# A change to a kernel

A Trainium2 kernel in raw Bass. Each change is traced through the code before it is run; then its result is given, and at the end why.

## The inputs

From the reference program:

~~~python
D_MODEL = 1024
BATCH = 1
SEQ = 256
DEPTH = 1
MEM_TOKENS = 256
EPS = 1e-6
MLA_HEADS = 8
MLA_NOPE = 64
MLA_ROPE = 32
MLA_V = 64
MLA_Q_RANK = 256
MLA_KV_RANK = 128
ROPE_BASE = 10000.0
Q_BLOCK = 128
HY_WIDTH = D_MODEL - MLA_HEADS * MLA_V
HY_ORDER = 2
HY_DIRS = 2
HY_BANDS = 16
HY_EMB = 1 + 2 * HY_BANDS
HY_FFN = 64
HY_TARGET = 1e-2
HY_FAST_PCT = 0.3
HY_SLOW_PCT = 1.5
OFF_Q = 0
OFF_KV = OFF_Q + MLA_Q_RANK
OFF_KR = OFF_KV + MLA_KV_RANK
OFF_HY = OFF_KR + MLA_ROPE
IN_COLS = OFF_HY + 3 * HY_WIDTH
MEM_HEADS = 4
MEM_HEAD_DIM = D_MODEL // MEM_HEADS
N_GROUPS = 4
EXPERTS_PER_GROUP = 8
TOP_K_IN_GROUP = 2
D_EXPERT = 256
D_MIX = D_MODEL
D_LRU = D_MIX // 2
D_ATTN = D_MIX - D_LRU
N_LRU_BLOCKS = 8
LRU_BLOCK = D_LRU // N_LRU_BLOCKS
CONV_WIDTH = 4
LRU_C = 8.0
N_HEADS = 8
HEAD_DIM = D_ATTN // N_HEADS
MOBA_BLOCK = 256
MOBA_TOPK = 3
Q_CHUNK = 32
REL_BUCKETS = 32
REL_MAX_DIST = 128
N_EXPERTS = N_GROUPS * EXPERTS_PER_GROUP
EXPERT_TOPK = 2
MOE_ROWS = 128
N_MOD = 6
def setup_inputs(seed=0):
    out = dict(first_inputs(seed))
    for name, value in second_inputs(seed + 1).items():
        if name != "x":
            out[name + "_2"] = value
    return out
def setup_inputs(seed=0):
    import zlib
    import numpy as np
    out = dict(_drawn_inputs(seed))
    spreads = {}
    factors = {'q_norm_g': 2.975,
     'hy_freq': 5.737,
     'attn_out_g': 3.166,
     'hy_out_g': 2.954,
     'cross_norm_g': 8.0,
     'mem_norm_g': 5.685,
     'ffn_norm_g': 3.702,
     'b_route_group': 7.656,
     'b_route_expert': 4.25,
     'final_norm_g': 20.798,
     'b_ada_2': 3.617,
     'conv_b_2': 8.0,
     'w_gate_a_2': 3.259,
     'b_gate_a_2': 64.0,
     'b_gate_x_2': 23.312,
     'rel_bias_2': 2.814,
     'norm_lru_g_2': 94.589,
     'norm_attn_g_2': 79.118,
     'ln1_b_2': 2.69,
     'b_router_group_2': 38.42,
     'b_router_expert_2': 60.756,
     'ln2_b_2': 2.76}
    for name, (base, spread) in spreads.items():
        noise = np.random.default_rng([zlib.crc32(name.encode()), seed]).standard_normal(out[name].shape)
        drawn = base * np.exp(spread * noise) if base else spread * noise
        out[name] = __import__('jax').numpy.asarray(drawn.astype(out[name].dtype))
    for name, factor in factors.items():
        out[name] = (out[name] * factor).astype(out[name].dtype)
    return out
~~~

## The kernel

This version passes the check below. Parts that the changes do not touch are left out, as marked.

~~~python
import itertools
from contextlib import ExitStack
import concourse.bass as bass
import numpy as np
from concourse import mybir
F32 = mybir.dt.float32
F32R = mybir.dt.float32r
I32 = mybir.dt.int32
ALU = mybir.AluOpType
ACT = mybir.ActivationFunctionType
AXX = mybir.AxisListType.X
P = 128
S = 256
D = 1024
KD = D // P
TT = S // P
H1, NOPE, ROPE, VD = 8, 64, 32, 64
# ... lines 18 to 29 left out
SORTED = NPAIR + PAD
NX = {b: NPAIR // w for b, w in WIN.items()}
XSTART, XEXPERT, XCOUNT, XRANK = NE, NE + 16, NE + 32, NE + 40
RING = 4
SLOT = 3 * KD * FE
# ... lines 35 to 50 left out
COL_AT, _n = {}, 0
for _name, _w in COLS:
    COL_AT[_name] = _n
    _n += _w
NCOL = _n
TABS = [("ident", P), ("stack", PAD), ("ones", P), ("tri", P), ("iota", NPAIR), ("g99", G), ("e99", EPG),
        ("negt", TT), ("ffold", 4), ("kcos", TT * ROPE), ("ksin", TT * ROPE), ("qtab", S)]
TAB_AT, _n = {}, 0
for _name, _w in TABS:
    TAB_AT[_name] = _n
    _n += _w
NTAB = _n
def _tables():
# ... lines 64 to 114 left out
    z = np.concatenate([(pos / S)[:, None], np.cos(za), -np.sin(za)], 1).T
    feat = np.zeros((P, S), f)
    feat[:EMB] = z[:, np.concatenate([p, [P], np.arange(S - 1, P, -1)])]
    n = np.arange(2 * S) - (S - 1)
    exact = BUCKETS // 2
    large = exact + (np.log(np.maximum(n, 1).astype(f) / f(exact)) / f(np.log(MAX_DIST / exact))
                     * f(BUCKETS - exact)).astype(np.int32)
    bucket = np.where(n < 0, BUCKETS, np.where(n < exact, n, np.minimum(large, BUCKETS - 1)))
    onehot = np.zeros((P, 2 * S), f)
    onehot[bucket, np.arange(2 * S)] = 1
# ... lines 125 to 133 stand in the diff
RUNG = [NE - 2, NE - 1]
MOE_AT = [UNITS1, UNITS1 + RUNG[0] + len(UNITS2)]
PLACE.update({n: UNITS1 + RUNG[0] + i for i, (n, _) in enumerate(UNITS2)})
GU = 2 * KD * FE
FEAT = S + 2 * FFN
STAGES = [("f1", 1, (1,)), ("hT", 4, (6, 7, 2, 4)), ("lat", 2, (3, 0)), ("f2", 1, (5,)), ("f3_0", 4, (1, 6, 7, 2)),
          ("f3_1", 4, (4, 3, 0, 5)), ("hy0", 2, (1, 6)), ("sp0", 5, (7, 2, 4, 3, 0)), ("sp1", 5, (2, 5, 3, 0, 7)),
          ("hy1", 2, (4, 5)), ("hyT0", 2, (1, 6)), ("latT", 2, (7, 0)), ("ada0", 1, (1,)), ("hy2", 2), ("hyT1", 2),
# ... lines 142 to 161 stand in the diff
STAGES += _moe_stages(1)
STAGES += [("ada10", 1, (1,))]
STAGES += [("uT", 4, (3, 4, 5, 6)), ("xl", 2, (7, 0)), ("adac11", 1, (2,)), ("aq", 2, (3, 4)),
           ("ga", 2, (5, 6)), ("gx", 2, (7, 0)), ("ak", 2, (1, 2)), ("g1r", 2, (3, 4))]
STAGES += [("yl", 2, (6, 7)), ("av", 2, (4, 5)), ("as0", 1, (0,)), ("as1", 1, (1,))]
for _h in range(H1):
    STAGES += [(f"aT{_h}", 1, (2,))] + ([(f"as{_h + 2}", 1, (_h % 2,))] if _h + 2 < H1 else [])
    STAGES += {0: [("lss", 1, (5,))], 1: [("wpa0", 2, (6, 7))], 4: [("wpa1", 2, (6, 7))],
               6: [("wpb0", 1, (1,)), ("wpb1", 2, (4, 5))], 7: [("asa", 1, (0,))]}.get(_h, [])
    STAGES += [(f"ap{_h // 2}", 1, ((3, 4, 5, 3)[_h // 2],))] if _h % 2 == 0 else []
STAGES += [("wpc0", 1, (2,)), ("ass", 1, (0,)), ("g2r", 2, (7, 3))]
STAGES += _moe_stages(2)
PLACE_AT, _n, _used = {}, 0, [0] * 8
BESIDE_ADA = (2, 3, 4, 5, 6, 7, 0)
_cycle = BESIDE_ADA
for _name, _w, *_at in STAGES:
    if _name == "zs1":
        _cycle, _n = tuple(range(8)), _b + 1
    for _j in range(_w):
        _b = _at[0][_j] if _at else _cycle[(_n + _j) % len(_cycle)]
        PLACE_AT[_name, _j] = (_b, _used[_b])
        _used[_b] += 1
    _n += 0 if _at else _w
# ... lines 185 to 194 stand in the diff
SPLIT = ["lat", "hy0", "hy1", "hy2", "mk0", "mk1", "mv0", "mv1", "wo0", "wo1", "mq0", "mq1", "mo0", "mo1",
         "win0", "win2", "win3", "win1", "win4", "wp0", "wp1"]
CHUNKS = KD // 2
PARTS = [(_s, _c) for _s in SPLIT[:-3] for _c in range(CHUNKS)] \
    + [(_s, _c) for _s, _c0 in (("win4", 0), ("wp0", 0), ("win4", 2), ("wp1", 0), ("wp0", 2), ("wp1", 2)) for _c in (_c0, _c0 + 1)]
SQUARES = [("x", 2), ("l", 4), ("m", 2), ("ao", 2), ("z", 2), ("c", 4), ("r", 4), ("f", 4)]
ROOTS = [(_t, 1) for _t in ("x", "lq", "lkv", "m", "ao", "z", "lru")]
MOMENTS = [(0, 1), (3, 0)]
DEVS = [("c", 0), ("c", 1), ("r", 0), ("r", 1), (0, 0), (0, 1), "f", "a", (1, 0), (1, 1), (2, 0), (2, 1), (3, 0), (3, 1)]
# ... lines 204 to 212 left out
def two_blocks(nc, A, out):
    ctx = ExitStack()
    with ctx:
# ... lines 216 to 234 left out
        with ExitStack() as again:
            def twice(name, shape):
                return again.enter_context(nc.sbuf_tensor(name, shape, F32))
            ring = twice("ring", [P, RING, SLOT])
# ... lines 239 to 241 left out
        rounded = {t.name: sb(t.name + "_r", shape, F32R)
                   for t, shape in ((ring, [P, RING, SLOT]), (HTf, [P, KD * S]), (XNf, [P, TT * D]), (arena, [P, AR]))}
        bank = [ctx.enter_context(nc.psum_tensor(f"bank{i}", [P, 512], F32)) for i in range(8)]
        bias_rows = nc.dram_tensor("bias_rows", (H1, 2 * S), F32, kind="Internal").ap()
# ... lines 246 to 259 left out
        def area(at, n):
            assert at + n <= AR
            return arena[:, at:at + n]
# ... lines 263 to 290 left out
        QT, KT = three(HTf[:, :], H1), three(XNf[:, :], H1)
# ... lines 292 to 296 left out
        at = 2 * KD * SORTED
        gu_sb = area(at, 512)
        expert_at = at
# ... lines 300 to 307 left out
        sel = three(area(at + 3584, 1024), TT)
        y_high, y_low, y_gated = area(at + 1024, 512), area(at + 1536, 512), area(KD * SORTED + NPAIR, 512)
        onto = {1: three(area(at + 2560, 512), 2), 2: three(area(KD * SORTED, 512), 2)}
        listed, listed_x = [area(at + 3072 + 64 * q, 64).rearrange("p (e c) -> p e c", c=2) for q in range(2)]
        hb_x = {b: three(area(at + 3456, 2 * w), 2) for b, w in WIN.items()}
        y_last, y_last_low = area(at + 5632, 512), area(at + 6144, 512)
        turn_x, cur = area(at + 3200, 64), three(area(at + 3296, 4), 2)
        ranked = {b: area(at + 4608, 512).rearrange("p (q g s) -> p q g s", q=4, s=w) for b, w in WIN.items()}
        pairs = area(at + 5120, 256).rearrange("p (q e c) -> p q e c", q=4, c=2)
        alpha = area(at + 5376, P)
# ... lines 318 to 320 left out
        oneh, relb, brow = area(at + 5632, 512), area(at + 5504, H1), area(at + 6144, 512)
        turned = area(0, S)
        route_at = at + 6656
# ... lines 324 to 327 left out
        BT = three(area(0, 3072), H1)
# ... lines 329 to 354 left out
        def ready(eng, stage, j=0):
            b, use = place(stage, j)
            eng.wait_ge(sem(f"bank_free{b}"), use + 1)
        def expert_banks(b):
            return [bank[i] for i in EXPERT[b]]
        def slot(i):
            return i % RING
        def arrived(eng, name):
            i = PLACE[name]
            eng.wait_ge(sem(f"slot_full{slot(i)}"), 16 * (i // RING + 1))
            return ring[:, slot(i), :]
        def vacated(sp, i):
# ... lines 367 to 369 left out
            for b, m in enumerate(MOE_AT):
# ... lines 371 to 373 left out
            name = next(n for n, q in PLACE.items() if q == prev)
            if name in ADA_DONE:
                sp.wait_ge(sem("ada_done"), ADA_DONE[name])
                return
            stage, j = LAST[name]
# ... lines 379 to 385 left out
        def part_at(name, c):
            cols = (dict(UNITS + UNITS2)[name]) // KD
            u = ring[:, slot(PLACE[name]), :]
# ... lines 389 to 397 left out
                        got(act, f"wpa{name[2]}", 1)
                    else:
                        act.wait_ge(sem("w_used"), 2 * SPLIT.index(name) + c - 1 - (name == "wp1"))
                if name in ("wp0", "wp1") and c >= 2:
                    act.wait_ge(sem("wp_gated"), 2 * int(name[2]) + c - 1)
                w, h = part_at(name, c)
                nc.scalar.activation(R(h), w, ACT.Copy).then_inc(sem("w_high"), 1)
        def low(dve, name, chunks):
            for c in chunks:
                dve.wait_ge(sem("w_high"), chunks_to(name, c))
# ... lines 408 to 414 stand in the diff
        ssq_o, rstd_o = stat(4), stat(4)
        ssq_c, rstd_c = stat(4), stat(2)
        ssq_r, rstd_r = stat(4), stat(2)
        ssq_f, sum_f, eps_f, dev_f, dev_u, scale_f = [stat(n) for n in (4, 2, 2, 2, 2, 2)]
        nmax, rsum, rinv = three(stat(16), H1), three(stat(16), H1), three(stat(16), H1)
        xmax, xsum, xinv = three(stat(8), XH), three(stat(8), XH), three(stat(8), XH)
        amax, asum, ainv = three(stat(16), H1), three(stat(16), H1), three(stat(16), H1)
        bn_ = [[stat(12) for _ in range(TT)] for _ in range(4)]
        mv_ = [three(stat(4), TT) for _ in range(4)]
# ... lines 424 to 427 left out
        sum_z, half_z, mean_z, ssq_z = [{at: bn_[at[0]][at[1]][:, q:q + 1] for at in MEANS} for q in (9, 8, 10, 11)]
# ... lines 429 to 449 left out
        mk8, tm8, mk8b = [{1: three(x1, NX[1]), 2: three(XNf[:, 512 * q:512 * q + NX[2] * NE], NX[2])}
                          for q, x1 in enumerate((area(KD * SORTED, 512), area(at + 3584, 512), area(at + 4096, 512)))]
        xst, xid, xrk = [{1: area(at + 5632 + q, 16), 2: XNf[:, 1536 + q:1552 + q]} for q in (0, 16, 32)]
# ... lines 453 to 461 left out
        def _(sp):
            def load(i, src, width):
                vacated(sp, i)
                sp.dma_start(ring[:, slot(i), 0:width], src).then_inc(sem(f"slot_full{slot(i)}"), 16)
            def experts(b):
                base = MOE_AT[b]
                w = W_MOE[b]
                if b == 0:
                    sp.wait_ge(sem("skip_z"), TT * ORDER)
                    for j in range(2):
# ... lines 472 to 478 stand in the diff
                first = 3 * RING
                ways = 2 - b
                def beside_ring(n, q):
                    e = RING + n % 2
                    sp.dma_start(outside[n][0][q], three(w[e, :, q * GU // 2:(q + 1) * GU // 2], 4)
                                 ).then_inc(sem(f"outside{n % 2}"), 16)
                def filled(stage, j=0):
                    k, use = place(stage, j)
                    sp.wait_ge(sem(f"bank_full{k}"), use + 1)
# ... lines 488 to 504 left out
                for e in range(RING + ways, first):
# ... lines 506 to 508 left out
                    sp.dma_start(ring[:, slot(base + q), 0:GU], w[e, :, 0:GU]).then_inc(sem(f"slot_full{slot(base + q)}"), 16)
                    sp.wait_ge(sem(f"down_done{b + 1}"), last_user + 1)
                    sp.dma_start(ring[:, slot(base + q), GU:SLOT], w[e, :, GU:SLOT]).then_inc(sem(f"slot_down{q}"), 16)
                with sp.Fori(first, NE - RING + 1, RING) as e0:
                    for r in range(RING):
                        q = (r - ways) % RING
                        s = slot(base + q)
                        src = w[bass.ds(e0 + r, 1)].rearrange("a p f -> p (a f)")
                        sp.wait_ge(sem(f"gu_done{b + 1}"), e0 + (r - RING + 1))
                        sp.dma_start(ring[:, s, 0:GU], src[:, 0:GU]).then_inc(sem(f"slot_full{s}"), 16)
                        sp.wait_ge(sem(f"down_done{b + 1}"), e0 + (r - RING + 1))
                        sp.dma_start(ring[:, s, GU:SLOT], src[:, GU:SLOT]).then_inc(sem(f"slot_down{q}"), 16)
                s = slot(base + 2 - 2 * b)
                sp.wait_ge(sem("routed"), b + 1)
                if b == 1:
# ... lines 524 to 526 left out
                    sp.dma_start(ring[:, slot(base + 3), 0:GU], src[:, 0:GU]).then_inc(sem(f"slot_full{slot(base + 3)}"), 16)
                    sp.wait_ge(sem("down_done2"), NE - RING + 1)
                    sp.dma_start(ring[:, slot(base + 3), GU:SLOT], src[:, GU:SLOT]).then_inc(sem("slot_down3"), 16)
                n = sp.value_load(tabi[0:1, XCOUNT:XCOUNT + 1], min_val=0, max_val=NX[b + 1] - 1)
                sp.wait_ge(sem(f"down_done{b + 1}"), NE - RING + 1 + b)
                with sp.If(n > 0):
                    with sp.Fori(0, n) as j:
                        e = sp.value_load(tabi[0:1, bass.ds(XEXPERT + b + j, 1)], min_val=0, max_val=NE - 1)
                        sp.wait_ge(sem(f"extra_down{b + 1}"), j + 1)
                        sp.dma_start(ring[:, s, :], w[bass.ds(e, 1)].rearrange("a p f -> p (a f)")
                                     ).then_inc(sem(f"extra_w{b + 1}"), 16)
                return n
            at = dict(UNITS)["filt"] - FEAT
# ... lines 540 to 543 left out
            sp.dma_start(ring[:, slot(0), at:at + FEAT], A["filt"][:, at:at + FEAT]).then_inc(sem("feat"), 16)
            load(PLACE["lat"], A["lat"], dict(UNITS)["lat"])
            sp.wait_ge(sem("tab"), 32)
            sp.dma_start(tab[:, P:NTAB], A["tab"][:, P:NTAB]).then_inc(sem("tab"), 16)
            sp.dma_start(ring[:, slot(0), 0:at], A["filt"][:, 0:at]).then_inc(sem(f"slot_full{slot(0)}"), 16)
            sp.dma_start(dft, A["dft"]).then_inc(sem("dft"), 16)
            early = ("hy0", "hy1", "ada0", "mla", "hy2")
            for name, width in [(n, dict(UNITS)[n]) for n in early] + UNITS[2 + len(early):]:
                load(PLACE[name], A[name], width)
# ... lines 553 to 556 left out
            for i, (name, width) in enumerate(UNITS2):
                if slot(MOE_AT[0] + RUNG[0] + i) == slot(MOE_AT[0] + 2) and i < RING:
# ... lines 559 to 568 left out
        def _(pe):
            mm, tr = nc.tensor.matmul, nc.tensor.transpose
            def occupy(stage, j, n, w=ident, x=T("iota")[:, 0:256]):
                b, use = place(stage, j)
                if use:
                    pe.wait_ge(sem(f"bank_free{b}"), use)
                for _ in range(n):
                    mm(bank[b][:, 0:256], w, x, start=True, stop=True)
# ... lines 577 to 615 left out
            def channel_out(stage, units, x, x_low, src):
                for u, name in enumerate(units):
# ... lines 618 to 635 left out
            fw = ring[:, slot(PLACE["filt"]), :]
# ... lines 637 to 639 left out
            occupy("hT", 0, 8, still[:, 0:P], still[:, P:P + 256])
# ... lines 641 to 678 left out
            def z_spectrum(n):
                for j, (m, src) in enumerate(zip(fwd, (zsum, zdiff, zdiff, zsum))):
# ... lines 681 to 683 left out
            def convolve(n):
                pe.wait_ge(sem("dft"), 16)
                pe.wait_ge(sem("product"), TT * (n + 1))
                for j, (m_r, f_r, m_i, f_i) in enumerate(((inv[0], 0, inv[1], 1), (inv[2], 1, inv[3], 0))):
# ... lines 688 to 691 left out
            def ada(i):
                first, end = ADA_SETS[i]
                w = three(arrived(pe, f"ada{i}")[:, 0:4096], KD)
                if i == first:
                    ada_bank[first] = take(pe, f"ada{first}")
                row = 6 - (i - first)
                for k in range(KD):
                    g = 32 * (k % 4)
                    last = mm(ada_bank[first][g:g + 32, :], cm[:, k, row:row + 32], w[:, k, :],
                              start=i == first and k < 4, stop=i == end - 1 and k >= 4)
                if i == end - 1:
                    full(last, f"ada{first}")
                else:
                    last.then_inc(sem("ada_done"), 1)
            def ada_col(i):
                first, end = ADA_SETS[i]
                n = end - first
                ready(pe, f"ada{first}")
                ps = take(pe, f"adac{i}")
                rows = stack.rearrange("p (h i) -> p h i", h=2)[:, :, 0:n] if n > 1 else ones[:, 0:1]
                w = 2 * n if n > 1 else 1
                for c in range(4):
                    last = mm(ps[:, w * c:w * c + w], ada_sum(i)[:, c * P:(c + 1) * P], rows, start=True, stop=True)
                full(last, f"adac{i}")
            pe.wait_ge(sem("tab"), 32)
            transposed("hT", XN, KD, "xn_x")
            occupy("lat", 0, 7, still[:, 0:P], still[:, P:P + 256])
# ... lines 719 to 729 left out
            for j, srcs in ((0, (lat[:, :, 0:P], lat[:, :, P:QR])), (1, (lat[:, :, QR:QR + KVR], krb))):
                ps = take(pe, "latT", j)
                for a, src in enumerate(srcs):
# ... lines 733 to 736 left out
            ada(0)
# ... lines 738 to 766 left out
            def mla_scores(h):
                ps = take(pe, f"sc{h}")
                for t in range(TT):
                    last = mm(ps[:, t * S:(t + 1) * S], QT[:, h, t * P:(t + 1) * P], KT[:, h, :], start=True, stop=True)
                full(last, f"sc{h}")
# ... lines 772 to 779 left out
            ada(1)
            z_spectrum(0)
            for t in range(TT):
                ready(pe, "uv", t)
            for h in range(H1):
                ready(pe, f"sc{h}")
                probs_T(f"pT{h}", prob[:, h % 2])
                if h + 2 < H1:
                    mla_scores(h + 2)
                if h < 5:
                    ada(h + 2)
# ... lines 791 to 797 stand in the diff
                    for kt in range(TT):
                        last = mm(ps[:, t * VD:(t + 1) * VD], probT[:, h % 2, kt, t * P:(t + 1) * P],
                                  V1[:, kt, h * VD:(h + 1) * VD], start=kt == 0, stop=kt == TT - 1)
                full(last, f"pv{h}")
                if h == 2:
                    convolve(0)
                if h == 5:
                    z_spectrum(1)
            transposed("memT", mem, KD, "xn_m")
            convolve(1)
            channel_out("mk", ["mk0", "mk1"], HT, low_x, banks_of("memT"))
            token_out("mv", ["mv0", "mv1"], HT, low_x, banks_of("memT"))
            for j in range(4):
                ps = take(pe, "mixT", j)
                src, c = (AO, 2 * j) if j < 2 else (Z, 2 * j - 4)
                for a in range(2):
                    for t in range(TT):
                        pe.wait_ge(sem("normed"), upto(NORMS, "ao_n" if j < 2 else "z_n", t))
                        to, part = ps[:, a * S + t * P:a * S + (t + 1) * P], src[:, t, (c + a) * P:(c + a + 1) * P]
# ... lines 817 to 826 stand in the diff
                ready(pe, "mk", h)
                ps = take(pe, f"xs{h}")
                for t in range(TT):
                    for k in range(2):
                        last = mm(ps[:, t * S:(t + 1) * S], QX[:, 2 * h + k, t * P:(t + 1) * P], KM[:, 2 * h + k, :],
                                  start=k == 0, stop=k == 1)
                full(last, f"xs{h}")
            x_scores(0)
            x_scores(1)
            occupy("xT0", 0, 3)
# ... lines 837 to 839 left out
            for h in range(XH):
                if h + 1 < XH:
                    x_turned(h)
                if h + 2 < XH:
                    x_scores(h + 2)
                ready(pe, f"xT{h}")
                ps = take(pe, f"xv{h}")
                for d in range(2):
                    if (h, d) == (XH - 2, 1):
                        x_turned(XH - 1)
                    for m in range(TT):
# ... lines 851 to 859 stand in the diff
                    full(mm(ps[:, :], ones, dg[:, 4 * j:4 * j + 4, :].rearrange("p a b -> p (a b)"),
                            start=True, stop=True), stage, j)
            def slot_lists(b, ps):
                for q in range(4):
                    last = mm(ps[:, 0:2 * NE], ranked[b][:, q].rearrange("p g s -> p (g s)"),
                              pairs[:, q].rearrange("p e c -> p (e c)"), start=q == 0, stop=q == 3)
                return last
            def moe(b):
                if b == 2:
                    pe.wait_ge(sem("diag2"), 1)
                    gate_row("g2r", diag2)
                    occupy("rT2", 0, 10)
                transposed(f"rT{b}", XN, KD, f"xn_r{b}")
                pe.wait_ge(sem("wr"), 16 * b)
                ps = take(pe, f"rt{b}")
                for k in range(KD):
                    ready(pe, f"rT{b}", k // 2)
                    g = 64 * (k % 2)
                    n = min(64, KD * (G + NE) - k * (G + NE))
                    last = mm(ps[g:g + n, 0:S], wr[:, b - 1, k * (G + NE):k * (G + NE) + n], HT[:, k, :],
                              start=k < 2, stop=k >= KD - 2)
                full(last, f"rt{b}")
                ps = take(pe, f"rl{b}")
                ready(pe, f"rt{b}")
                for t in range(TT):
# ... lines 885 to 892 stand in the diff
                def start_sum(js):
                    for j in js:
                        acc[j] = take(pe, f"sct{b}", j)
                        mm(acc[j][:, :], ident if b == 1 else alpha, X[:, j // 2, (j % 2) * 512:(j % 2 + 1) * 512],
                           start=True, stop=False)
                start_sum(range(3 if b == 1 else 4))
                occupy(f"cnt{b}", 0, 2)
                pe.wait_ge(sem("hot"), 2 * b - 1)
                ps = take(pe, f"cnt{b}")
                def token_places(out, more):
# ... lines 903 to 917 left out
                occupy(f"gx{b}", 0, 1 if b == 1 else 2)
                def gather(k, t):
                    for i, x in enumerate((xn_high, xn_low)):
# ... lines 921 to 937 left out
                def beside_first():
# ... lines 939 to 941 left out
                    if b == 1:
# ... lines 943 to 945 left out
                        full(mm(ps[0:H1, :], relb[0:BUCKETS + 1, :], oneh[0:BUCKETS + 1, :], start=True, stop=True), "bias")
# ... lines 947 to 1007 left out
                def gate_arrived(e, r):
# ... lines 1009 to 1014 left out
                    pe.wait_ge(sem(f"slot_full{slot(base + q)}"), (e - r) * (16 // RING) + 16 * (i // RING + 1))
                    return halves(ring[:, slot(base + q), :])
                def down_arrived(e, r):
# ... lines 1018 to 1024 left out
                    return ring[:, slot(base + q), GU:SLOT]
# ... lines 1026 to 1058 left out
                for e in range(unrolled):
                    step(e, e % RING, ({0: (0, 1), 1: (0,)}).get(e, ()))
# ... lines 1061 to 1071 left out
                with pe.If(n > 0):
                    with pe.Fori(0, n) as j:
                        w = ring[:, slot(base + 4 - 2 * b), :]
# ... lines 1075 to 1090 left out
            occupy("xl", 0, 4)
            ada(10)
            transposed("uT", XN, KD, "xn_u")
            ada(11)
            channel_out("xl", ["win0"], HT, low_x, banks_of("uT"))
            ada_col(11)
# ... lines 1097 to 1116 left out
            def first_scores(c):
                if c == 1:
# ... lines 1119 to 1122 left out
                    occupy("aT0", 0, 4)
# ... lines 1124 to 1159 left out
            def beside(h):
                if h == 0:
                    occupy("ap0", 0, 2)
# ... lines 1163 to 1169 left out
                elif h in (4, 5):
                    if h == 4:
                        occupy("ap2", 0, 2)
# ... lines 1173 to 1181 left out
            for h in range(H1):
# ... lines 1183 to 1187 left out
                if h + 2 < H1:
# ... lines 1189 to 1211 left out
        def _(act):
# ... lines 1213 to 1243 left out
            dec = ring[:, slot(PLACE["filt"]), 2048:4096]
# ... lines 1245 to 1281 left out
            def copies(stage, dsts):
                for j, dst in enumerate(dsts):
# ... lines 1284 to 1289 left out
            def ada_evac(i):
                stage = f"ada{ADA_SETS[i][0]}"
                ps = got(act, stage)
                free(A_(ada_sum(i), ps[:, :], ACT.Copy), stage)
# ... lines 1294 to 1346 left out
            def mla_exp(h):
                ps = got(act, f"sc{h}")
# ... lines 1349 to 1352 left out
                free(last, f"sc{h}")
            mla_exp(0)
            mla_exp(1)
            for h in range(H1):
                if h == 5:
                    ada_evac(6)
                ps = got(act, f"pT{h}")
                if h >= 2:
                    got(act, f"pv{h - 2}")
                free(A_(probT[:, h % 2, :, :], three(ps[:, :], TT), ACT.Copy), f"pT{h}")
                if h + 2 < H1:
                    mla_exp(h + 2)
                if h == 0:
                    act.wait_ge(sem("product"), TT)
                    act.dma_start(mem, A["mem"].rearrange("(t p) d -> p t d", p=P)).then_inc(sem("mem_in"), 16)
                if h == 4:
                    act.wait_ge(sem("mem_in"), 16)
                    act.wait_ge(sem("zed"), TT)
# ... lines 1371 to 1376 stand in the diff
            high(act, "mk0", (2, 3))
            act.wait_ge(sem("zed"), 2 * TT)
            squares("z", lambda t: Z[:, t, :], lambda t: junk[:, 0:HW], ssq_o[:, 2:4], lambda t: None)
            high(act, "mk1", (0, 1))
            channel_evac("mk", KM, 2, None)
            high(act, "mk1", (2, 3))
            high(act, "mv0", (0, 1))
            ps = got(act, "mk", 2)
            A_(KM[:, 4, :], ps[:, 0:S], ACT.Copy)
            free(A_(KM[:, 5, :], ps[:, S:2 * S], ACT.Copy), "mk", 2)
            for u in range(2):
                high(act, f"mv{u}", (2, 3))
                high(act, ("mv1", "wo0")[u], (0, 1))
                ps = got(act, "mv", 2 * u)
                free(A_(VM[:, 0, u * 512:(u + 1) * 512], ps[:, :], ACT.Copy), "mv", 2 * u)
            high_evac("mixT", HT, 4, lambda k: C("attn_out_g", k))
# ... lines 1393 to 1399 left out
                    act.wait_ge(sem("eps"), n)
                    act.wait_ge(sem("squares"), squared[0])
                    A_(dev[:, t:t + 1], sums[:, 2 + t:3 + t], ACT.Sqrt, scale=1.0 / D, bias=eps[:, t:t + 1]
                       ).then_inc(sem("dev"), 1)
            high(act, "wo0", (2, 3))
            high(act, "wo1", (0, 1, 2))
            for t in range(TT):
                half_squares("wo", 0, t, ssq_c)
            high(act, "wo1", (3,))
            act.wait_ge(sem("zeros"), 1)
# ... lines 1410 to 1416 stand in the diff
            channel_evac("mq", QX, 2, None)
            high(act, "mq1", (2, 3))
            ps = got(act, "mq", 2)
            A_(QX[:, 4, :], ps[:, 0:S], ACT.Copy)
            free(A_(QX[:, 5, :], ps[:, S:2 * S], ACT.Copy), "mq", 2)
            link(A_(idle, eps_2, ACT.Exp))
            def x_out(h):
                ps = got(act, f"xv{h}")
                A_(R(oT[:, 2 * h:2 * h + 2, :]), three(ps[:, :], 2), ACT.Copy).then_inc(sem("x_high"), 1)
            for h in range(XH):
# ... lines 1427 to 1441 left out
            high(act, "mo0", (0,))
# ... lines 1443 to 1445 left out
            high(act, "mo0", (1,))
            x_out(XH - 2)
            x_out(XH - 1)
            high(act, "mo0", (2, 3))
            high(act, "mo1", (0, 1, 2))
            for t in range(TT):
                half_squares("mo", 0, t, ssq_r)
            high(act, "mo1", (3,))
            link(A_(idle, eps_2, ACT.Sqrt))
            deviations("mo", ssq_r, eps_r, dev_r, 2)
            def moe(b):
                if b == 1:
                    gain, shift = (lambda k: C("ffn_norm_g", k)), None
                else:
                    gain, shift = (lambda k: mod[:, 32 + k:33 + k]), (lambda k: mod[:, 24 + k:25 + k])
                act.wait_ge(sem("normed"), upto(NORMS, f"xn_r{b}", 0))
                A_(R(xn_high[:, 0, :]), XN[:, 0, :], ACT.Copy).then_inc(sem("xn_high"), 1)
                if b == 2:
# ... lines 1464 to 1471 stand in the diff
                act.wait_ge(sem("logits"), 2 * b - 1)
                A_(ex2, m2, ACT.Exp).then_inc(sem("logit_exp"), 1)
                act.wait_ge(sem("logits"), 2 * b)
                A_(gex, cand4, ACT.Exp).then_inc(sem("logit_exp"), 1)
                for k in (0, 1, 2, 3, 4, 6) if b == 1 else range(0, KD, 2):
                    ps = got(act, f"gx{b}", k)
                    if shift is None:
                        last = A_(xsT[:, k, 0:NPAIR], ps[:, :], ACT.Copy, scale=gain(k))
                    else:
# ... lines 1481 to 1508 left out
                for e in range(RING):
# ... lines 1510 to 1514 left out
                    elif b == 1:
                        ps = got(act, "bias")
                        free(A_(brow[0:H1, :], ps[0:H1, :], ACT.Copy), "bias")
                        ready(act, "bias")
                        act.dma_start(bias_rows, brow[0:H1, :]).then_inc(sem("bias_out"), 16)
# ... lines 1520 to 1574 left out
            for o, nk in ((0, S), (S, P)):
                act.dma_start(BT[:, :, o:o + nk], bass.AP(bias_rows.tensor, P, [[1, P], [2 * S, H1], [1, nk]])
# ... lines 1577 to 1585 left out
            ada_evac(11)
# ... lines 1587 to 1645 left out
            for h in range(H1):
# ... lines 1647 to 1650 left out
                if h + 2 < H1:
# ... lines 1652 to 1705 left out
        def _(dve):
# ... lines 1707 to 1801 left out
            def modulation(i):
                ps = got(dve, f"adac{i}")
                first, end = ADA_SETS[i]
                n = end - first
                to, bias = [v.rearrange("p (i c) -> p c i", c=4) for v in (mod[:, 4 * first:4 * end], C("b_ada_2", 4 * first, 4 * n))]
                if n == 1:
                    free(V.tensor_tensor(to, three(ps[:, 0:4], 4), bias, ALU.add), f"adac{i}")
                    return
                parts = ps[:, 0:8 * n].rearrange("p (c h i) -> p c h i", c=4, h=2)
                link(V.tensor_tensor(to, parts[:, :, 0, :], bias, ALU.add))
                free(V.tensor_tensor(to, to, parts[:, :, 1, :], ALU.add), f"adac{i}")
# ... lines 1813 to 1907 left out
            V.tensor_copy(KT[64:128, :, :], latTb[64:128, 3:4, :].broadcast_to([64, H1, S])).then_inc(sem("k_rope"), 1)
# ... lines 1909 to 1938 left out
            def mla_max(h):
                ps = got(dve, f"sc{h}")
# ... lines 1941 to 1948 left out
            for h in range(H1):
                if h + 2 < H1:
                    mla_max(h + 2)
                ready(dve, f"sc{h}")
                link(V.reciprocal(rinv[:, h, :], rsum[:, h, :]))
                if h == 5:
                    modulation(6)
                ps = got(dve, f"pv{h}")
                free(V.tensor_tensor(AO[:, :, h * VD:(h + 1) * VD], three(ps[:, 0:TT * VD], TT),
                                     rinv[:, h, :].unsqueeze(2).broadcast_to([P, TT, VD]), ALU.mult), f"pv{h}")
# ... lines 1959 to 1965 left out
            low(dve, "mk0", (0, 1))
            low_evac("memT", HT, low_x, 4, lambda k: C("mem_norm_g", k))
            gated(1, lambda: low(dve, "mk0", (2,)))
            low(dve, "mk0", (3,))
            dve.wait_ge(sem("zed"), 2 * TT)
            normalised("ao", lambda t: AO[:, t, :], lambda t: AO[:, t, :], rstd_o, "ao_n")
            low(dve, "mk1", (0, 1))
            normalised("z", lambda t: Z[:, t, :], lambda t: Z[:, t, :], rstd_o[:, 2:4], "z_n")
            channel_evac("mk", KM, 2, None)
            low(dve, "mk1", (2, 3))
            low(dve, "mv0", (0, 1))
            channel_evac("mk", KM, 4, None, even=3)
            for u in range(2):
                low(dve, f"mv{u}", (2, 3))
                low(dve, ("mv1", "wo0")[u], (0, 1))
                ps = got(dve, "mv", 2 * u + 1)
                free(V.tensor_copy(VM[:, 1, u * 512:(u + 1) * 512], ps[:, :]), "mv", 2 * u + 1)
            low_evac("mixT", HT, low_m, 4, lambda k: C("attn_out_g", k))
# ... lines 1984 to 1993 left out
                    ps = got(dve, stage, j)
                    x = X[:, t, u * 512:(u + 1) * 512]
                    free(V.tensor_tensor(x, x, ps[:, :], ALU.add), stage, j)
            def scaled(tag, dev, rstd, done):
                for t in range(TT):
                    dve.wait_ge(sem("dev"), DEVS.index((tag, t)) + 1)
                    link(V.reciprocal(rstd[:, t:t + 1], dev[:, t:t + 1]))
                    V.tensor_scalar(XN[:, t, :], X[:, t, :], rstd[:, t:t + 1], None, ALU.mult).then_inc(sem("normed"), 1)
                norm_done(done)
# ... lines 2003 to 2009 stand in the diff
            low(dve, "mq1", (2, 3))
            channel_evac("mq", QX, 4, None, even=3)
            def x_max(h):
                ps = got(dve, f"xs{h}")
                link(V.reduce_max(xmax[:, h, :], three(ps[:, :], TT), AXX))
                V.tensor_scalar(xmax[:, h, :], xmax[:, h, :], -float(XHD ** -0.5), None, ALU.mult
                                ).then_inc(sem("x_max"), 1)
            def x_out(h):
                ps = got(dve, f"xv{h}")
# ... lines 2019 to 2033 left out
            low(dve, "mo0", (0, 1))
            x_out(XH - 2)
            x_out(XH - 1)
            residual("mo", ("mo0", "mo1"), "r", ssq_r, eps_r)
# ... lines 2038 to 2056 left out
            def moe(b):
# ... lines 2058 to 2063 left out
                channel_evac(f"rT{b}", HT, 4, gain, shift)
# ... lines 2065 to 2070 left out
                ps = got(dve, f"rl{b}")
# ... lines 2072 to 2074 left out
                free(V.tensor_tensor(L, lg, biasr[b - 1].unsqueeze(1).broadcast_to([P, TT, G + NE]), ALU.add), f"rl{b}")
                ready(dve, f"rl{b}")
# ... lines 2077 to 2089 left out
                                           ohg.unsqueeze(3).broadcast_to([P, TT, G, EPG]),
                                           oh.unsqueeze(2).broadcast_to([P, TT, G, EPG]), ALU.mult)
                link(V.tensor_tensor(cand8, oh1, oh2, ALU.add))
                outer(M12, cand8).then_inc(sem("hot"), 1)
                dve.wait_ge(sem("hot"), 2 * b - 1)
                for t in range(TT):
                    last = V.tensor_tensor_scan(ahead_of[:, t, 1:NE + 1], M12[:, t, :], zero32, 0.0, ALU.add, ALU.add)
                last.then_inc(sem("hot"), 1)
                V.tensor_tensor(m2, i2, m1, ALU.subtract).then_inc(sem("logits"), 1)
                V.tensor_tensor(cand4, lgg, gmx.unsqueeze(2).broadcast_to([P, TT, G]), ALU.subtract
# ... lines 2100 to 2107 stand in the diff
                free(of_tokens(got(dve, f"cnt{b}")), f"cnt{b}")
                ready(dve, f"cnt{b}")
                link(V.reduce_sum(pos_both, prod4.rearrange("p k t e -> p (k t) e"), AXX))
                iota = T("iota")
                for t in range(TT):
                    link(V.tensor_scalar(R(sel[:, t, :]), iota, pos1[:, t:t + 1], None, ALU.is_equal))
                    V.scalar_tensor_tensor(out=R(sel[:, t, :]), in0=iota, scalar=pos2[:, t:t + 1], in1=R(sel[:, t, :]),
                                           op0=ALU.is_equal, op1=ALU.add).then_inc(sem(f"sel{b}"), 1)
                dve.wait_ge(sem("logit_exp"), 2 * b - 1)
                dve.wait_ge(sem("logit_exp"), 2 * b)
# ... lines 2118 to 2134 left out
                def sorted_part(k, ps, cols):
                    if shift is None:
                        return V.tensor_scalar(xsT[:, k, cols], ps[:, cols], gain(k), None, ALU.mult)
                    return V.tensor_scalar(xsT[:, k, cols], ps[:, cols], gain(k), shift(k), ALU.mult, ALU.add)
                def sorted_out(k):
                    ps = got(dve, f"gx{b}", k)
                    if k == KD - 1:
                        sorted_part(k, ps, slice(0, WIN[b])).then_inc(sem("pad"), 1)
                    free(sorted_part(k, ps, slice(WIN[b] if k == KD - 1 else 0, NPAIR)), f"gx{b}", k)
                if b == 2:
# ... lines 2145 to 2150 stand in the diff
                wide, gu_sum, sg, hb, xwin = expert_tiles(b)
                V.memset(xsT[:, :, NPAIR:SORTED], 0.0).then_inc(sem("pad"), 1)
                dve.wait_ge(sem("pad"), 3 * b - 2)
                second = window(1, 1)
                for k in range(5 if b == 1 else 3, KD, 2):
                    sorted_out(k)
                dve.wait_ge(sem("pad"), 3 * b)
                for k in range(0, KD):
                    ready(dve, f"gx{b}", k)
                V.tensor_copy(xwin[:, 1], xsT[:, :, bass.ds(second, wide)]).then_inc(sem(f"xwin{b}"), 1)
# ... lines 2161 to 2208 left out
                mk, tm, mb = mk8[b][r], tm8[b][r], mk8b[b][r]
# ... lines 2210 to 2219 left out
                def extra_slots():
                    link(V.tensor_tensor(mk, slots, each(xe1), ALU.is_ge))
                    link(V.tensor_tensor(mb, slots, each(xi1), ALU.is_lt))
                    link(V.tensor_tensor(mk, mk, mb, ALU.mult))
                    link(V.tensor_tensor(tm, slots, each(xe1), ALU.subtract))
                    link(V.tensor_scalar(tm, tm, 1.0, float(wide), ALU.add, ALU.mult))
                def extra_starts():
                    link(V.tensor_tensor(mb, tm, mk, ALU.mult))
# ... lines 2228 to 2233 left out
                    link(V.tensor_tensor(tm, tm, mk, ALU.mult))
                    link(V.reduce_sum(xst[b][r, 0:n], tm, AXX))
                def extra_experts():
                    link(V.tensor_tensor(mk, mk, each(T("iota")[r, 0:NE]), ALU.mult))
                    link(V.reduce_sum(xid[b][r, 0:n], mk, AXX))
# ... lines 2239 to 2405 left out
            modulation(11)
# ... lines 2407 to 2443 left out
            def a_norm(h):
                dve.wait_ge(sem("a_prob"), TT * (h + 1))
                link(V.reciprocal(ainv[:, h, :], asum[:, h, :]))
                for t, cols in enumerate((slice(0, P), slice(P, P + S))):
# ... lines 2448 to 2489 left out
            for h in range(H1):
# ... lines 2491 to 2498 left out
                if h + 1 < H1:
# ... lines 2500 to 2504 left out
                if h + 2 < H1:
# ... lines 2506 to 2587 left out
        def _(pool):
# ... lines 2589 to 2612 left out
            for n, m in enumerate((krb[:, :, :], cm[:, :, :], zero32)):
# ... lines 2614 to 2616 left out
            for b, name in enumerate(("rbias", "rbias_2")):
# ... lines 2618 to 2665 left out
def _arrays(i):
# ... lines 2667 to 2686 left out
    uq = g["w_uq"][0].reshape(QR, H1, NOPE + ROPE)
    half = ROPE // 2
    uq = np.concatenate([uq, uq[:, :, NOPE + half:], uq[:, :, NOPE:NOPE + half]], 2).reshape(QR, H1 * P)
    ukv = g["w_ukv"][0].reshape(KVR, H1, NOPE + VD)
    a["mla"] = np.concatenate([_ktiles(uq), ukv[:, :, :NOPE].reshape(KVR, -1), ukv[:, :, NOPE:].reshape(KVR, -1)], 1)
    for name, key in (("mk", None), ("mv", None), ("wo", "w_out"), ("mq", "w_mq"), ("mo", "w_mo"), ("wp", "w_out_2")):
        w = g["w_mkv"][0][:, :D] if name == "mk" else g["w_mkv"][0][:, D:] if name == "mv" else g[key][0]
        for u in range(2):
            a[f"{name}{u}"] = _ktiles(w[:, u * 512:(u + 1) * 512])
    for u in range(12):
        a[f"ada{u}"] = _ktiles(g["w_ada_2"][0][:, u * 512:(u + 1) * 512])
# ... lines 2698 to 2704 left out
    for q, name in enumerate(("w_gate_a_2", "w_gate_x_2")):
# ... lines 2706 to 2724 left out
~~~

## The check

Each version is built for the chip and then run in the instruction-level simulator with its race detector on. The run must end, and the outputs must be finite and agree with the reference within bounds. A version can fail by a data race, a semaphore race, a deadlock, NaN or inf, wrong values, a read of memory that it has not written, or a refusal by the build. The simulator fills memory that was never written with NaN and refuses most reads of bytes that still belong to an earlier tile.

## Change 1, to the kernel above

~~~diff
--- before.py
+++ after.py
@@ -125,9 +125,8 @@
     return t, dft, filt, feat, onehot
 UNITS = [("filt", 2048 + 2048 + 512 + 64 + 256 + 64 + 64), ("lat", KD * LAT), ("hy0", KD * HW), ("hy1", KD * HW), ("hy2", KD * HW),
          ("ada0", 4096), ("mla", 2 * H1 * P + H1 * NOPE + H1 * VD)] \
-    + [(f"ada{i}", 4096) for i in range(1, 7)] \
-    + [(n, 4096) for n in ("mk0", "mk1", "mv0", "mv1", "wo0", "wo1", "ada7", "mq0", "mq1", "mo0", "mo1", "ada8",
-                           "ada9")]
+    + [(f"ada{i}", 4096) for i in range(1, 9)] \
+    + [(n, 4096) for n in ("mk0", "mk1", "mv0", "mv1", "wo0", "wo1", "ada9", "mq0", "mq1", "mo0", "mo1")]
 UNITS1 = len(UNITS)
 UNITS2 = [(n, 4096) for n in ("ada10", "win0", "ada11", "win2", "win3", "win1", "win4", "wp0", "wp1")]
 PLACE = {n: i for i, (n, _) in enumerate(UNITS)}
@@ -142,20 +141,20 @@
           ("uq", 4), ("uk", 4), ("uv", 2), ("hyT2", 2)]
 STAGES += [("sc0", 1), ("sc1", 1), ("zs0", 4)]
 for _h in range(H1):
-    STAGES += [(f"pT{_h}", 1)] + ([(f"sc{_h + 2}", 1)] if _h + 2 < H1 else []) + ([("adac6", 1)] if _h == 5 else []) + [(f"pv{_h}", 1)]
+    STAGES += [(f"pT{_h}", 1)] + ([(f"sc{_h + 2}", 1)] if _h + 2 < H1 else []) + ({5: [("adac6", 1)], 6: [("ada7", 1)]}.get(_h, [])) + [(f"pv{_h}", 1)]
     if _h == 2:
         STAGES += [("cv0", 2)]
     if _h == 5:
         STAGES += [("zs1", 4)]
-STAGES += [("memT", 4), ("cv1", 2), ("mk", 4), ("mv", 4), ("mixT", 4), ("wo", 4), ("ada7", 1), ("cT", 4), ("adac7", 1), ("mq", 4),
+STAGES += [("memT", 4), ("cv1", 2), ("mk", 4), ("mv", 4), ("mixT", 4), ("wo", 4), ("ada9", 1), ("adac8", 1), ("cT", 4), ("adac9", 1), ("mq", 4),
            ("xs0", 1), ("xs1", 1)]
 for _h in range(XH):
     STAGES += [(f"xT{_h}", 1)] + ([(f"xs{_h + 2}", 1)] if _h + 2 < XH else []) + [(f"xv{_h}", 1)]
-STAGES += [("ada8", 1), ("mo", 4)]
+STAGES += [("mo", 4)]
 EXPERT = {1: (6, 7, 5, 0), 2: (4, 5, 6, 7)}
 def _moe_stages(b):
     one = b == 1
-    return [(f"rT{b}", 4, ((5, 6, 1, 0), (7, 4, 5, 6))[b - 1])] + [(f"rt{b}", 1, ((2,), (4,))[b - 1]), (f"rl{b}", 1, ((3,), (5,))[b - 1])] + [("adac9", 1, (4,))] * one \
+    return [(f"rT{b}", 4, ((5, 6, 1, 0), (7, 4, 5, 6))[b - 1])] + [(f"rt{b}", 1, ((2,), (4,))[b - 1]), (f"rl{b}", 1, ((3,), (5,))[b - 1])] \
         + ([("cnt1", 1, (7,)), ("cns1", 1, (0,)), ("sct1", 4, (1, 2, 3, 4))] if one else [("sct2", 4, (0, 1, 2, 3)), ("cnt2", 1, (6,)), ("cns2", 1, (7,))]) \
         + [(f"gx{b}", 8, ((5, 6, 7, 0, 5, 6, 7, 0), (4, 5, 6, 7, 4, 5, 6, 7))[b - 1])] \
         + ([("slots1", 1, (0,)), ("bias", 1, (5,))] if one else [("slots2", 1, (5,))])
@@ -185,10 +184,10 @@
 LAST = {"filt": ("sp1", 2), "lat": ("lat", 1), "hy0": ("hy0", 1), "hy1": ("hy1", 1), "hy2": ("hy2", 1), "mla": ("uv", 1)}
 for _s, _st in (("mk", "mk"), ("mv", "mv"), ("wo", "wo"), ("mq", "mq"), ("mo", "mo")):
     LAST.update({f"{_s}0": (_st, 1), f"{_s}1": (_st, 3)})
-LAST.update({f"ada{_i}": (f"adac{_i}", 0) for _i in (6, 7, 11)})
-LAST["ada9"] = ("ada8", 0)
-ADA_SETS = {_i: _s for _s in ((0, 7), (7, 8), (8, 10), (10, 12)) for _i in range(*_s)}
-ADA_DONE = {f"ada{_i}": _n + 1 for _n, _i in enumerate((0, 1, 2, 3, 4, 5, 8, 10))}
+LAST.update({f"ada{_i}": (f"adac{_i}", 0) for _i in (6, 9, 11)})
+LAST["ada8"] = ("ada7", 0)
+ADA_SETS = {_i: _s for _s in ((0, 7), (7, 9), (9, 10), (10, 12)) for _i in range(*_s)}
+ADA_DONE = {f"ada{_i}": _n + 1 for _n, _i in enumerate((0, 1, 2, 3, 4, 5, 7, 10))}
 LAST.update({f"win{_i}": (_st, 1) for _i, _st in enumerate(("xl", "yl", "aq", "ak", "av"))})
 LAST.update({"wp0": ("wpb1", 0), "wp1": ("wpb1", 1)})
 MIX = {(0, 0): ("wpb0", 0), (0, 1): ("wpc0", 0), (1, 0): ("wpb1", 0), (1, 1): ("wpb1", 1)}
@@ -408,7 +407,7 @@
                 w, h = part_at(name, c)
                 nc.vector.tensor_tensor(R(w), w, R(h), ALU.subtract).then_inc(sem("w_low"), 1)
         def ada_sum(i):
-            return area(at + 3584, 512) if i == 9 else ring[:, slot(PLACE[f"ada{i}"]), 4096:4608]
+            return area(0, 512) if i == 8 else ring[:, slot(PLACE[f"ada{i}"]), 4096:4608]
         ssq_x, rstd_x = stat(2), stat(2)
         ssq_l, rstd_l = stat(4), stat(4)
         ssq_m, rstd_m = stat(2), stat(2)
@@ -472,7 +471,7 @@
                         k, use = place("mixT", j)
                         sp.wait_ge(sem(f"bank_full{k}"), use + 1)
                     sp.dma_start(outside[0][1], w[RING, :, GU:SLOT]).then_inc(sem("outside0"), 16)
-                for e in ((2, 0, 1, 3), range(RING))[b]:
+                for e in range(RING):
                     load(base + e, w[e, :, 0:GU], GU)
                     sp.dma_start(ring[:, slot(base + e), GU:SLOT], w[e, :, GU:SLOT]
                                  ).then_inc(sem(f"slot_down{e}"), 16)
@@ -791,7 +790,7 @@
                 elif h == 5:
                     ada_col(6)
                 else:
-                    occupy(f"pv{h}", 0, 1)
+                    ada(h + 1)
                 ready(pe, f"pT{h}")
                 ps = take(pe, f"pv{h}")
                 for t in range(TT):
@@ -817,10 +816,11 @@
                         last = mm(to, part, turned_back(ident), start=True, stop=True) if j >= 2 and t else tr(to, part, ident)
                 full(last, "mixT", j)
             token_out("wo", ["wo0", "wo1"], HT, low_m, banks_of("mixT"))
-            ada(7)
-            occupy("cT", 0, 3)
+            ada(9)
+            ada_col(8)
+            occupy("cT", 0, 2)
             transposed("cT", XN, KD, "xn_c")
-            ada_col(7)
+            ada_col(9)
             channel_out("mq", ["mq0", "mq1"], HT, low_m, banks_of("cT"))
             def x_scores(h):
                 ready(pe, "mq", h)
@@ -851,9 +851,8 @@
                         last = mm(ps[:, d * S:(d + 1) * S], VM[:, m, h * XHD + d * P:h * XHD + (d + 1) * P],
                                   probT[:, h % 2, m, :], start=m == 0, stop=m == TT - 1)
                 full(last, f"xv{h}")
-            ada(8)
             token_out("mo", ["mo0", "mo1"], oT, low_m, [(f"xv{h}", 0) for h in range(XH)])
-            ada(9)
+            occupy("rT1", 0, 3)
             def gate_row(stage, dg):
                 for j in range(2):
                     ps = take(pe, stage, j)
@@ -885,8 +884,6 @@
                     last = mm(ps[:, t * 64:t * 64 + G + NE], turned[:, t * P:(t + 1) * P], stack[:, 0:G + NE],
                               start=True, stop=True)
                 full(last, f"rl{b}")
-                if b == 1:
-                    ada_col(9)
                 acc = {}
                 if b == 2:
                     pe.wait_ge(sem("diag2"), 2)
@@ -1371,6 +1368,7 @@
                     for t in range(TT):
                         square(junk_m, three(mem[:, t, :], 2), ssq_m[:, t:t + 1])
             high(act, "mk0", (0, 1))
+            ada_evac(8)
             ready(act, "pv7")
             squares("ao", lambda t: AO[:, t, :], lambda t: junk[:, 0:HW], ssq_o, lambda t: None)
             high_evac("memT", HT, 4, lambda k: C("mem_norm_g", k))
@@ -1410,7 +1408,7 @@
             link(A_(idle, eps_2, ACT.Sqrt))
             high(act, "mq0", (0, 1))
             deviations("wo", ssq_c, eps_c, dev_c, 1)
-            ada_evac(7)
+            ada_evac(9)
             high_evac("cT", HT, 4, lambda k: C("cross_norm_g", k))
             high(act, "mq0", (2, 3))
             high(act, "mq1", (0, 1))
@@ -1464,8 +1462,6 @@
                     A_(alpha, ident, ACT.Copy, scale=ALPHA).then_inc(sem("diag2"), 1)
                 channel_evac(f"rT{b}", HT, 4, gain, shift)
                 A_(R(xn_high[:, 1, :]), XN[:, 1, :], ACT.Copy).then_inc(sem("xn_high"), 1)
-                if b == 1:
-                    ada_evac(9)
                 ps = got(act, f"rt{b}")
                 free(A_(turned, ps[:, 0:S], ACT.Copy), f"rt{b}")
                 link(A_(idle, eps_2, ACT.Exp))
@@ -2003,7 +1999,8 @@
             residual("wo", ("wo0", "wo1"), "c", ssq_c, eps_c, lambda: low(dve, "mq0", (0, 1)))
             scaled("c", dev_c, rstd_c, "xn_c")
             low_evac("cT", HT, low_m, 4, lambda k: C("cross_norm_g", k))
-            modulation(7)
+            modulation(8)
+            modulation(9)
             low(dve, "mq0", (2, 3))
             low(dve, "mq1", (0, 1))
             channel_evac("mq", QX, 2, None)
@@ -2100,8 +2097,6 @@
                                 ).then_inc(sem("logits"), 1)
                 outer(M1, oh1)
                 link(outer(M2, oh2))
-                if b == 1:
-                    modulation(9)
                 def of_tokens(ps):
                     return V.tensor_tensor(prod4, M_both, three(ps[:, 0:2 * NE], TT).unsqueeze(1).broadcast_to([P, 2, TT, NE]),
                                            ALU.mult)
@@ -2145,6 +2140,7 @@
                     sorted_out(1)
                 rank_of_slot(b, iota[:, 0:WIN[b]]).then_inc(sem("lists"), 1)
                 if b == 1:
+                    ready(dve, "adac8")
                     ready(dve, "adac9")
                     link(V.tensor_scalar(mod[:, 8:16], mod[:, 8:16], 1.0, None, ALU.add))
                     V.tensor_scalar(mod[:, 32:40], mod[:, 32:40], 1.0, None, ALU.add).then_inc(sem("mod"), 1)
~~~

### Trace

1. Hunks in order.
 - UNITS: ada7 and ada8 move ahead of mk0, ada9 goes where ada7 stood, and the tail ada8, ada9 goes.
 - STAGES: ada7 is placed at head 6; ada9, adac8, cT, adac9 follow wo; the ada8 stage before mo and adac9 on bank 4 are removed.
 - LAST, ADA_SETS and ADA_DONE: sets become (7,9) and (9,10).
 - ada_sum: set 7–8 is put in `area(0, 512)`.
 - Sync: first expert loads go in order 0,1,2,3.
 - PE: `ada(h + 1)` at heads 6 and 7; ada(9), ada_col(8), ada_col(9) around cT; ada(8) and ada(9) near mo go, with `occupy("rT1", 0, 3)` added; ada_col(9) leaves moe.
 - ACT: ada_evac(8) after part of mk0, ada_evac(9) before cT, and the one in moe removed.
 - DVE: modulation(8), modulation(9) after cT; moe's removed; a `ready(dve, "adac8")` added.

2. Ring places. filt 0 to mla 6, ada1–ada8 at 7–14, mk0 15, mk1 16, mv0 17, mv1 18, wo0 19, wo1 20, ada9 21, mq0 22, mq1 23, mo0 24, mo1 25. UNITS1 is 26, as before (7+6+13 against 7+8+11), so MOE_AT and the UNITS2 places do not move. Base 26 is slot 2; experts 0–3 land in slots 2, 3, 0, 1, whose last units are mq0, mq1, mo0, mo1. Ascending load order follows the order in which these retire. The old order 2,0,1,3 matched ada8 sitting at place 24.

3. Slot releases. ada7 (13, slot 1) follows ada3, done count 4. ada8 (14, slot 2) follows ada4, count 5. mk0 (slot 3) follows ada5, count 6. mk1 (slot 0) follows ada6, through adac6. mv0 follows ada7, `ADA_DONE` 7. mv1 follows ada8 through `("ada7", 0)`. mo1 follows ada9 through adac9. Is the count right? `last.then_inc(sem("ada_done"), 1)` fires for 0–5 (1 to 6), 7 (7) and 10 (8); 6, 8, 9, 11 end their sets and call `full`. The tuple `(0, 1, 2, 3, 4, 5, 7, 10)` agrees.

4. Does ada8's slot retire too early? Its sum is not in its slot, so the last reader is the final matmul of the set, and that matmul fills stage ada7. The set's sum lies in the arena instead. ada9's sum stays in its own slot 1 at 4096:4608, and that slot is held until adac9, which reads it.

5. PE order against STAGES. h = 0..4 issue ada(2)..ada(6), h = 5 ada_col(6), h = 6 ada(7), h = 7 ada(8). Stage order at head 6 is pT6, ada7, pv6; code order is the same. ada(8) has `i != first`, so it reuses `ada_bank[7]`. After wo the code takes ada9, adac8, cT, adac9, mq, matching the list.

6. Banks after zs1. With s the first bank of zs1: zs1 s..s+3, pT6 s+4, ada7 s+5, pv6 s+6, pT7 s+7, pv7 s, memT s+1..s+4, cv1 s+5 and s+6. Nothing takes s+5 while the ada7 group is open, so the start flags (k < 4 at i = 7, one per 32-row quadrant) do not collide with another group. The Trainium skill's PSUM page says a starting matmul clears bits only over its bank and written quadrants; the four quadrants open separately and ada(8) adds to them with start False.

7. Can this deadlock? convolve(1) needs bank s+5 freed, by `ada_evac(8)` on ACT. That sits behind `high(act, "mk0", (0, 1))`, which needs mk0's load, which needs ada5's matmuls only, and the full of ada7, from head 7. memT, issued ahead of convolve(1), takes zs1 and pT6 banks. None of these need cv1. The DVE consumer of cv1, `gated(1,...)`, comes after low_evac of memT, whose ACT half follows the evacuation. No cycle appears. The take of ada7 at head 6 waits for whichever head-5 stage held its bank; ACT and DVE finish head 5 (sc7, adac6) without pT6.

8. Banks around cT. Let wo be a..a+3, ada9 a+4, adac8 a+5, cT a+6, a+7, a, a+1, adac9 a+2, mq a+3..a+6. mq's third use needs adac8 freed; `modulation(8)` stands before `low(dve, "mq0", (2, 3))`, and adac8 is issued before cT. ada_col(9) waits for `ready(pe, "ada9")`, freed by `ada_evac(9)`, ahead of ACT's cT evacuation. This order runs through.

9. Mod columns. Set (7,9) gives `mod[:, 28:36]`, n = 2, so adac8 uses four columns per c, 16 in all, and `parts = ps[:, 0:16]`. Set (9,10) gives 36:40 by the n == 1 path. Together these cover 28:40, as the sets (7,8) and (8,10) did. cm rows: 6 and 5 for 7 and 8; 6 for 9, the same windowing as before. The `+ 1.0` on 32:40 now spans two writers; `ready(dve, "adac8")` and `ready(dve, "adac9")` wait on both frees before it. Each reads one PSUM input, the other being SBUF, which is legal.

10. Removed blocks in moe. adac9 on bank 4 goes; sct1 takes bank 4 next, with its use number recomputed from STAGES. ACT goes from xn_high to rt1 with its own `got`. DVE's `link(outer(M2, oh2))` stays ahead of of_tokens. The old `ready` inside ada_col guarded only its own sum. `occupy("rT1", 0, 3)` waits for bank 5's earlier uses and writes before transposed takes it.

11. Is `area(0, 512)` free? ACT writes it at `ada_evac(8)`, after ada(8), possibly while pv7 and memT are still running; ada_col(8) reads it after wo. Printed tenants of columns 0 on are `turned = area(0, S)`, `BT` and the sorted tokens, all of the moe or second half. ACT writes turned only after rt1 is full, a matmul issued after adac8's on the in-order PE, so that reuse is ordered. The arena tenants of the mixing and memory-attention phases (V1, prob, the low parts, KM, VM, the spectra) have their addresses in left-out lines. The `outside` buffers are also unplaced; expert loads into `outside[0][1]` can begin once mixT is full, before ada_col(8). This cannot be settled from the print.

12. Is the read of that sum ordered with its write? `ready(pe, "ada7")` in ada_col(8) waits for the free that the ACT copy itself increments, so those bytes are written and complete.

13. Weighing. Places, release counts, stage order, bank uses and mod ranges all agree, and every dependency traced runs forward. The riskiest access is ACT's write of `area(0, 512)`: its read is closed by `ready(pe, f"ada{first}")`, while its freedom from earlier tenants rests on unseen addresses. If it failed, a data race there would come first. The printed lines show no fault, so a pass is forecast.

Verdict before the run: it passes the check (chance of passing: 70 in 100).

### Result

The version passed the check. It also gave the right result on a Trainium2 chip.

## Why change 1 passed

A near version failed with a data race:

~~~text
RaceCondition: Single-core race (core 0)
READ(ring) without proper synchronization with prior op WRITE(ring_r) which is Activation instruction #178, but this READ is only synchronized with Activation instructions through #176.
Prior Instruction I-4883 : ACT Activation wait:S[slot_full2]>=96 out=[dt.float32r@ring_r_set+16384:[[24576, 128], [1, 1024]]] in=[dt.float32@ring_set+12288:[[24576, 128], [1, 1024]], 0, 1, 0] func=ActivationFunctionType.Copy  update:S[w_high]++1
[cut]
~~~

From that version to this one:

~~~diff
--- before.py
+++ after.py
@@ -408,5 +408,5 @@
                 nc.vector.tensor_tensor(R(w), w, R(h), ALU.subtract).then_inc(sem("w_low"), 1)
         def ada_sum(i):
-            return ring[:, slot(PLACE[f"ada{i}"]), 4096:4608]
+            return area(0, 512) if i == 8 else ring[:, slot(PLACE[f"ada{i}"]), 4096:4608]
         ssq_x, rstd_x = stat(2), stat(2)
         ssq_l, rstd_l = stat(4), stat(4)
~~~

The easiest place to break is where the summed ada rows of set (7, 9) wait for `ada_col(8)`. ada8 is unit 14, slot 2. `LAST["ada8"] = ("ada7", 0)` hands that slot on at stage ada7, but PE reads the sum only after wo. Until then mv1 (18) and mq0 (22) pass through slot 2.

The near version kept the sum at `4096:4608` of that slot. Its message shows the collision: `wait:S[slot_full2]>=96` is 16·(22//4+1), so the write belongs to mq0. Input offset 12288 is the start of slot 2 (2·6144 elements), and output offset 16384 is 4096 further on. ACT therefore wrote mq0's first rounded chunk over `4096:5120`, covering the sum. The reader is cut; likely it is the `ada_col(8)` matmul, since no printed wait orders `high(act, "mq0", (0, 1))` behind it and the repair moves only the sum that it reads. By the printed ACT order, mv1's rounded parts would overwrite the sum earlier still; the message does not report that.

`return area(0, 512) if i == 8 else ...` takes the sum out of the recycled slot. `ready(pe, f"ada{first}")` orders its read after ACT's copy. ada9's sum may stay in slot 1, because mo1 waits for adac9. The rule is in the code: a slot's release, or a later wait of the engine that overwrites, must cover every reader of the bytes in it that its next units overwrite.

The trace in hindsight. Step 4 decided it by noting that the sum "lie[s] in the arena instead" of ada8's slot, but it did not name what would overwrite it there: the rounded parts of mv1 and mq0 at 4096 and up.

Step 11 is false in "expert loads into `outside[0][1]` can begin once mixT is full, before ada_col(8)". That DMA is in `experts(0)`, which comes after the loop that loads all of `UNITS`, so on the in-order sync queue mo1's load must already have gone. That load is released by adac9, which PE issues after `ada_col(8)`.

Step 11's other doubt, arena tenants in left-out lines, is settled only by the run: the race detector found no conflict on `area(0, 512)`, and the outputs agreed with the reference, so nothing still needed there was overwritten in order either.

To carry over. When a change releases a buffer slot at an earlier stage, check every piece of data parked in that slot, its spare columns included, against the last reader, and list what the slot's next units write beyond their loaded width.
